# A change to a kernel

A Trainium2 kernel in raw Bass. Each change is traced through the code before it is run; then its result is given, and at the end why.

## The inputs

From the reference program:

~~~python
D_MODEL = 1024
BATCH = 1
SEQ = 512
DEPTH = 2
DEC_BATCH = 1
DEC_SEQ = 32
PAST_LEN = 512
CHUNK = 64
Q_BLOCK = 128
N_EVEN = (DEPTH + 1) // 2
N_ODD = DEPTH // 2
A_WIDTH = D_MODEL // 2
A_QK_DIM = 64
A_V_DIM = 2 * A_QK_DIM
A_HEADS = A_WIDTH // A_V_DIM
B_WIDTH = D_MODEL // 2
B_DK = 128
B_HEADS = B_WIDTH // B_DK
B_DV = B_WIDTH // B_HEADS
C_WIDTH = D_MODEL
C_DK = 128
C_DV = 128
C_HEADS = C_WIDTH // C_DK
CONV_W = 4
D_FF = 2816
EVEN_PROJ = 3 * A_WIDTH + 4 * B_WIDTH
ODD_PROJ = 4 * C_WIDTH + 2 * C_HEADS
NORM_EPS = 1e-6
DIFF_NORM_EPS = 1e-5
kernel_name = 'hybrid_streaming_encoder_step'
~~~

The reference program's inputs, by name, type and shape:

~~~text
x_prompt: float32 [1, 512, 1024]
x_sample: float32 [1, 32, 1024]
cache_attn_k: float32 [1, 1, 512, 4, 2, 64]
cache_attn_v: float32 [1, 1, 512, 4, 128]
state_hgrn: float32 [1, 1, 4, 128, 128]
state_delta: float32 [1, 1, 8, 128, 128]
cache_conv: float32 [1, 1, 3, 3072]
ffn1_norm: float32 [2, 1024]
ffn1_w_in: float32 [2, 1024, 5632]
ffn1_w_out: float32 [2, 2816, 1024]
mix_norm: float32 [2, 1024]
ffn2_norm: float32 [2, 1024]
ffn2_w_in: float32 [2, 1024, 5632]
ffn2_w_out: float32 [2, 2816, 1024]
even_w_in: float32 [1, 1024, 3584]
diff_lambda: float32 [1, 4, 64]
diff_norm: float32 [1, 128]
hgrn_lb_logits: float32 [2, 512]
hgrn_norm: float32 [1, 128]
even_w_out: float32 [1, 1024, 1024]
odd_w_in: float32 [1, 1024, 4112]
conv_w: float32 [1, 4, 3072]
delta_A_log: float32 [1, 8]
delta_dt_bias: float32 [1, 8]
delta_norm: float32 [1, 128]
odd_w_out: float32 [1, 1024, 1024]
final_norm: float32 [1024]
~~~

## The kernel

This version passes the check below. Parts that the changes do not touch are left out, as marked.

~~~python
import math
from contextlib import ExitStack
import numpy as np
import concourse.bass as bass
from concourse import mybir
F32 = mybir.dt.float32
F32R = mybir.dt.float32r
I32 = mybir.dt.int32
ACT = mybir.ActivationFunctionType
ALU = mybir.AluOpType
AX_X = mybir.AxisListType.X
ds = bass.ds
P = 128
D = 1024
KT = D // P
SEQ = 512
DEC = 32
T = SEQ + DEC
TOKENS = (slice(0, 288), slice(288, T))
PCOLS = (slice(224, 512), slice(0, T - 288))
# ... lines 21 to 24 left out
UW = 256
# ... lines 26 to 28 left out
KH = KT // 2
# ... lines 30 to 47 left out
        self.sem = ctx.enter_context(nc.semaphore(name))
        self.credit = credit
    def at(self, count):
        value = count + self.credit
        return max(value, 0) if isinstance(value, int) else value
# ... lines 53 to 56 left out
        self.sem, self.credit = sem, credit
# ... lines 58 to 65 left out
def constants():
# ... lines 67 to 82 left out
    return {
        "c_hmask": hmask.reshape(P, LEVELS * HEADS * 64),
        "c_ident": np.eye(P, dtype=np.float32),
# ... lines 86 to 96 left out
        self.nc, self.at, self.end = nc, start, end
# ... lines 98 to 103 left out
def program(nc, io, stop_after=None):
    with ExitStack() as ctx:
        build(nc, ctx, io)
def build(nc, ctx, io):
# ... lines 108 to 115 left out
    def again(first, count):
        return Later(first.sem, first.credit + count)
    x = sb("x", [P, KT, T])
    raw = [sb(f"raw{s}", [P, KT, UW]) for s in range(2)]
    wh = [sb("wh0", [P, KT, UW], F32R)]
    wl = [sb("wl0", [P, KT, UW], F32R)]
    rstd = sb("rstd", [P, T])
    sq = [sb(f"sq{s}", [P, T]) for s in range(2)]
    ident = sb("ident", [P, P])
    ones = sb("ones", [P, P])
    COLS = 7 * KT + 7 * 24 + 8 + 3
    cols = sb("cols", [P, COLS])
    eps = sb("eps", [P, 2])
    adt = sb("adt", [P, 16])
    lamv = sb("lamv", [P, 8])
    pick = sb("pick", [48, 16], F32R)
    ps = ctx.enter_context(nc.psum_tensor("ps", [P, 8, 512], F32))
    gain = lambda n, m: cols[:, m * 7 + n:m * 7 + n + 1]
    gain_at = lambda n, m: cols[:, ds(m * 7 + n, 1)]
    conv_col = lambda ch, r: cols[:, ds(7 * KT + ch * 7 + r, 1)]
# ... lines 136 to 150 left out
    wh.append(base.buf("wh1", [P, KT, UW], F32R))
    wl.append(base.buf("wl1", [P, KT, UW], F32R))
# ... lines 153 to 156 left out
    xh = base.buf("xh", [P, KT, T], F32R)
    xl = base.buf("xl", [P, KT, T], F32R)
# ... lines 159 to 163 left out
    rows_gain = load.buf("rows_gain", [7, D])
# ... lines 165 to 179 left out
    wsum_first = [w.buf(f"wsum_first{i}", [P, 4, KH, P]) for i, w in enumerate(wsum_at)]
# ... lines 181 to 262 left out
    both = lambda where, name: [where.buf(f"{name}{g}", [P, HEADS, BLK]) for g in range(2)]
# ... lines 264 to 294 left out
    hi_done = sig("hi_done", 2)
    lo_done = sig("lo_done", 2)
    unit_done = sig("unit_done", 2)
    in_loaded = sig("in_loaded")
    in2_loaded = sig("in2_loaded")
    late_loaded = sig("late_loaded")
    vec_loaded = sig("vec_loaded")
    consts_set = sig("consts_set")
    xt_done = sig("xt_done")
    cols_psum = sig("cols_psum")
    cols_ready = sig("cols_ready")
# ... lines 306 to 308 left out
    x_ready = sig("x_ready")
    xh_ready = sig("xh_ready")
    xl_ready = sig("xl_ready")
# ... lines 312 to 316 left out
    gate_psum = sig("gate_psum")
# ... lines 318 to 418 left out
    dl_vt = again(hg_vt, NB + 1)
    dl_kt = again(hg_kt, NB + 1)
# ... lines 421 to 441 left out
    dl_o = again(hg_o, NB + 1)
    dl_oc = again(hg_oc, NB + 1)
    dl_osq = again(hg_osq, NB + 1)
    dl_oss = again(hg_sum, NB + 1)
    dl_ort = again(hg_root, NB + 1)
    dl_orc = again(hg_rec, NB + 1)
    dl_on = again(hg_on, NB + 1)
    dl_ot = again(hg_turn, NB + 1)
    dl_og = again(hg_og, NB + 1)
    dl_hi = again(hg_hi, NB + 1)
    dl_lo = again(hg_lo, NB + 1)
# ... lines 453 to 455 left out
    sm_tables = sig("sm_tables")
    sm_psum = again(cols_psum, 2)
    sm_act = again(xt_done, 8)
    sm_dve = again(cols_ready, 2)
    sm_scaled = again(lam_psum, 1)
# ... lines 461 to 467 stand in the diff
    y_dve = again(an_mul, 4)
    y_stored = again(in2_loaded, 16)
    U_FFN = [0, 19, 20, 41]
    U_EVEN = 1
    U_ODD = 21
# ... lines 473 to 475 left out
        def __init__(self, f, at, kind, pair, s=0, part=0):
# ... lines 477 to 515 left out
    outs_before = [7 * (u.seven // 2) + 3 * u.s for u in sevens] + [7 * (len(sevens) // 2)]
    first_seven = [u[2 * LEAD_PAIRS].seven for u in ffns]
    by_raw = {u.raw: u for units in ffns for u in units}
    plain_of = {raw_index(c): c for c in range(42)}
    def entry(op):
        e = op_entry[op]
# ... lines 522 to 528 stand in the diff
        sp.dma_start(rows_lb[:], io["hgrn_lb_logits"]).then_inc(late_loaded.sem, 16)
        for r, name in enumerate(("diff_norm", "hgrn_norm", "delta_norm")):
            sp.dma_start(rows_g3[r:r + 1, :], io[name]).then_inc(late_loaded.sem, 16)
        sp.dma_start(row_lam[:, 0:256], io["diff_lambda"].rearrange("a r d -> a (r d)")).then_inc(late_loaded.sem, 16)
        sp.dma_start(row_lam[:, 256:264], io["delta_A_log"]).then_inc(late_loaded.sem, 16)
        sp.dma_start(row_lam[:, 264:272], io["delta_dt_bias"]).then_inc(late_loaded.sem, 16)
    def split_hi(act, u, slot, kt=KT):
        act.wait_ge(raw_loaded[slot].sem, raw_loaded[slot].at(8 * (raw_index(u) - slot) + 16))
        act.wait_ge(unit_done.sem, unit_done.at(u - 1))
        if u in whole_after_ring:
            act.wait_ge(op_used.sem, op_used.at(whole_after_ring[u]))
        nc.scalar.activation(wh[slot][:, 0:kt, :], raw[slot][:, 0:kt, :], ACT.Copy).then_inc(hi_done.sem, 1)
    def split_lo(dve, u, slot, kt=KT):
        dve.wait_ge(hi_done.sem, hi_done.at(u + 1))
        nc.vector.tensor_tensor(wl[slot][:, 0:kt, :], raw[slot][:, 0:kt, :], wh[slot][:, 0:kt, :].bitcast(F32),
                                ALU.subtract).then_inc(lo_done.sem, 1)
# ... lines 545 to 547 left out
    def mm3(pe_out, slot, k, c, rh, rl, rk, first, last):
        w_hi = wh[slot][:, k, c * P:(c + 1) * P]
        w_lo = wl[slot][:, k, c * P:(c + 1) * P]
        for a, (w, r) in enumerate(((w_hi, rh), (w_hi, rl), (w_lo, rh))):
            for b in range(2):
                ins = nc.tensor.matmul(ps[:, 2 * pe_out + b, PCOLS[b]], w, r[:, rk, TOKENS[b]],
                                       start=first and a == 0, stop=last and a == 2)
        return ins
    def gain_of(n, m):
# ... lines 557 to 567 stand in the diff
    def feed_dve(dve, n, m):
        dve.wait_ge(xh_ready.sem, xh_ready.at(8 * n + m + 1))
        nc.vector.scalar_tensor_tensor(out=tile(xl, m), in0=tile(x, m), scalar=gain_of(n, m),
                                       in1=tile(xh, m).bitcast(F32), op0=ALU.mult,
                                       op1=ALU.subtract).then_inc(xl_ready.sem, 1)
    def feed_pool(pool, n):
# ... lines 574 to 582 left out
    def stats_pe(pe, n):
        pe.wait_ge(ssq_done.sem, ssq_done.at(8 * (n + 1)))
        for b in range(2):
            ins = nc.tensor.matmul(ps[:, 6 + b, PCOLS[b]], ones[:], ssq[:, TOKENS[b]], start=True, stop=True)
        ins.then_inc(ssq_psum.sem, 1)
    def stats_act(act, n):
        act.wait_ge(ssq_psum.sem, ssq_psum.at(n + 1))
        nc.scalar.activation(two(ssq[:]), halves(3), ACT.Sqrt, scale=1.0 / D, bias=eps[:, 0:1]).then_inc(rms_ready.sem, 1)
# ... lines 591 to 593 left out
    def slot_free(pe, n, slot):
        pe.wait_ge(x_ready.sem, x_ready.at(8 * n + 5 + slot))
# ... lines 596 to 622 left out
    def op_split_hi(act, u, i):
# ... lines 624 to 628 left out
        if op in op_first:
            act.wait_ge(unit_done.sem, unit_done.at(op_first[op]))
# ... lines 631 to 637 left out
        nc.vector.tensor_tensor(lo[:, 0:nk, :], op_source(u, i), hi[:, 0:nk, :].bitcast(F32), ALU.subtract).then_inc(op_lo.sem, 1)
    def block3(pe_out, op, nk, rh, rl, rk, first, last):
        w_hi, w_lo = entry(op)
        for k in range(nk):
            for a, (w, r) in enumerate(((w_hi, rh), (w_hi, rl), (w_lo, rh))):
                for b in range(2):
# ... lines 644 to 664 stand in the diff
            if u.s == 0:
                pe.wait_ge(gate_scaled.sem, gate_scaled.at(2 * LEAD_PAIRS * f + 2 * j + c - 1))
            else:
                if j == 0 and c == 1:
                    pe.wait_ge(rms_ready.sem, rms_ready.at(n + 1))
                    if f == 0:
                        pe.wait_ge(cols_ready.sem, cols_ready.at(2))
                        pe.wait_ge(lam_step.sem, lam_step.at(1))
                if j == 0 and f:
                    slot_free(pe, n, 2 + c)
                pe.wait_ge(h_made.sem, h_made.at(2 * FJ * f + 2 * j + c - 1))
            for h in range(2):
                op = u.op + 2 * c + h
                pe.wait_ge(op_lo.sem, op_lo.at(op + 1))
                block3(2 * u.s + c, op, KH, xh, xl, KH * h, h == 0, h == 1).then_inc(op_used.sem, 1)
    def ffn_seven_pe(pe, u, n):
        f = u.f
        first = u.seven == first_seven[f]
        for i, o in enumerate(S_ORDER):
# ... lines 684 to 687 left out
            if i == 0:
                if first:
# ... lines 690 to 694 left out
            elif i == 1 and not first:
# ... lines 696 to 706 left out
            w_hi, w_lo = entry(op)
            bank = S_BANK[i] + (u.s if S_BANK[i] == 0 else 0)
            for k in range(KH):
                for a, (w, r) in enumerate(((w_hi, 7 + o), (w_hi, o), (w_lo, 7 + o))):
# ... lines 711 to 728 left out
    def ffn_last_pe(pe, u, n):
        f, q = u.f, u.pair
        last_up = ffns[f][u.at - q - 1]
        for i, (c, h) in enumerate(last_blocks(u)):
            op = u.op + i
            pe.wait_ge(op_lo.sem, op_lo.at(op + 1))
            if h == 0:
# ... lines 736 to 742 left out
                else:
                    pe.wait_ge(x_ready.sem, x_ready.at(8 * n + 2 * (q - 2) + c + 1))
# ... lines 745 to 780 left out
    def bop_normed(dve, f, n, k):
        first = 6 if k < KH else 4
        nc.vector.scalar_tensor_tensor(out=bopf[:, first:first + 2, k % KH, :], in0=two(x[:, k, :]), scalar=gain(n, k),
                                       in1=two(rstd[:]), op0=ALU.mult, op1=ALU.mult).then_inc(bop_norm.sem, 1)
    def ffn_lead_act(act, f, n):
# ... lines 786 to 796 left out
        if f == 0:
            act.wait_ge(lam_step.sem, lam_step.at(3))
            nc.scalar.activation(lamv[:, 2:4], lamv[:, 0:2], ACT.Exp).then_inc(lam_exp.sem, 1)
# ... lines 800 to 849 left out
    def ffn_lead_dve(dve, f, n):
        g0, units, c0 = 2 * LEAD_PAIRS * f, ffns[f], U_FFN[f]
        def gate(j, c):
            if j == 0 and c == 0:
                dve.wait_ge(gate_psum.sem, gate_psum.at(f + 1))
            elif j == 0:
                dve.wait_ge(unit_done.sem, unit_done.at(c0 + 1))
# ... lines 857 to 961 left out
    def ffn_last_act(act, u, n, next_unit, final):
# ... lines 963 to 968 left out
        for c in range(2):
            feed_act(act, n, 2 * u.pair + c, c, not final)
# ... lines 971 to 979 left out
    def tail_dve(dve, u):
# ... lines 981 to 984 left out
        elif u.kind == "mid":
            x_update(dve, u, 3)
    def x_update(dve, u, c):
        m = 4 * u.pair + c
        dve.wait_ge(op_used.sem, op_used.at(u.op + c + 1))
        if u.part:
            dve.wait_ge(x_part.sem, x_part.at(part_updates(u, m - 7)))
        nc.vector.scalar_tensor_tensor(out=two(x[:, m, :]), in0=halves(2 + c % 2), scalar=0.5, in1=two(x[:, m, :]),
                                       op0=ALU.mult, op1=ALU.add).then_inc(x_part.sem, 1)
    def ffn_seven_dve(dve, u):
        before, pair, outs, side = ffns[u.f][u.at - 1], u.seven // 2, outs_before[u.seven], u.seven % 2
# ... lines 996 to 1032 left out
            dve.wait_ge(block_out.sem, block_out.at(outs + 4))
            nc.vector.tensor_tensor(sq[0][:], sq[0][:], gbuf[0][:], ALU.mult).then_inc(h_made.sem, 1)
    def ffn_mid_dve(dve, u):
        before, v = ffns[u.f][u.at - 1], ffns[u.f][u.at + 1]
        tail_dve(dve, before)
        weight_sum_dve(dve, v, 0)
# ... lines 1039 to 1048 stand in the diff
        x_update(dve, u, 1)
        op_split_lo(dve, v, 4)
        op_split_lo(dve, v, 5)
        x_update(dve, u, 2)
        op_split_lo(dve, v, 6)
    def ffn_last_dve(dve, u, n, next_unit, final):
        f, q = u.f, u.pair
        before = ffns[f][u.at - 1]
# ... lines 1057 to 1063 left out
        elif next_unit is not None:
            split_lo(dve, next_unit, 0)
        for c in range(2):
# ... lines 1067 to 1069 left out
            nc.vector.scalar_tensor_tensor(out=two(x[:, m, :]), in0=halves(2 * u.s + c), scalar=0.5, in1=two(x[:, m, :]),
                                           op0=ALU.mult, op1=ALU.add).then_inc(x_ready.sem, 1)
        for c in range(2):
            m = 2 * q + c
            if final:
                dve.wait_ge(x_ready.sem, x_ready.at(8 * n + m + 1))
                nc.vector.tensor_scalar(yt[:, m, :], x[:, m, :], gain(6, m), None, ALU.mult).then_inc(y_scaled.sem, 1)
            else:
                feed_dve(dve, n, m)
# ... lines 1079 to 1087 left out
    def out_pe(pe, u0, o, parts, rh, rl, n, src_ready, between=None, jj0=0):
        for jj in range(jj0, 2):
            for q in range(2):
                for i, (k0, k1) in enumerate(parts):
# ... lines 1092 to 1094 left out
                    pe.wait_ge(lo_done.sem, lo_done.at(u + 1))
# ... lines 1096 to 1108 left out
                    for c in range(2):
                        if i == 0:
                            pe.wait_ge(x_ready.sem, x_ready.at(8 * n + 4 * jj + 2 * q + c - 3))
# ... lines 1112 to 1117 left out
                    last.then_inc(unit_done.sem, 1)
    def hgrn_part(pe, slot, rh, rl):
        for b in range(2):
            pe.wait_ge(hg_lo.sem, hg_lo.at(3 if b == 0 else 5))
            for c in range(2):
                for k in range(KT // 2, KT):
                    w_hi, w_lo = wh[slot][:, k, c * P:(c + 1) * P], wl[slot][:, k, c * P:(c + 1) * P]
                    for a, (w, r) in enumerate(((w_hi, rh), (w_hi, rl), (w_lo, rh))):
                        last = nc.tensor.matmul(ps[:, 2 * c + b, PCOLS[b]], w, r[:, k, TOKENS[b]],
                                                start=False, stop=k == KT - 1 and a == 2)
                if b == 1:
                    last.then_inc((res_psum if c == 0 else unit_done).sem, 1)
    def out_act(act, u0, parts, n, end, split_made=False):
        final = end
        def pair(jj, q, end):
# ... lines 1133 to 1136 left out
            for c in range(2):
                feed_act(act, n, 4 * jj + 2 * q + c, c, not final)
# ... lines 1139 to 1141 left out
    def out_dve(dve, u0, o, parts, n, scale, end, split_made=False):
        final = end
        def pair(jj, q, end):
            for i in range(len(parts)):
                step = q * len(parts) + i
                if not (end and q == 1 and i == len(parts) - 1) and not (split_made and jj == 0 and q == 0):
                    split_lo(dve, u0 + 2 * len(parts) * jj + step + 1, (step + 1) % 2, next_kt(parts, i))
            for c in range(2):
# ... lines 1150 to 1152 left out
                else:
                    dve.wait_ge(unit_done.sem, unit_done.at(u0 + len(parts) * (2 * jj + q + 1)))
                nc.vector.scalar_tensor_tensor(out=two(tile(x, m)), in0=halves(2 * q + c), scalar=scale,
                                               in1=two(tile(x, m)), op0=ALU.mult, op1=ALU.add).then_inc(x_ready.sem, 1)
            if final:
                for c in range(2):
                    m = 4 * jj + 2 * q + c
                    dve.wait_ge(x_ready.sem, x_ready.at(8 * n + m + 1))
                    nc.vector.tensor_scalar(yt[:, m, :], x[:, m, :], gain(6, m), None, ALU.mult).then_inc(y_scaled.sem, 1)
            else:
                for c in range(2):
                    feed_dve(dve, n, 4 * jj + 2 * q + c)
# ... lines 1165 to 1167 left out
    def raw_free(sp, index):
        if index < 2:
            return
        if index - 2 in plain_of:
            sp.wait_ge(lo_done.sem, lo_done.at(plain_of[index - 2] + 1))
# ... lines 1173 to 1209 left out
    def even_tile_done(eng, tp):
        if tp % 2 == 0:
            eng.wait_ge(proj_c0.sem, proj_c0.at(tp // 2 + 1))
        else:
            eng.wait_ge(unit_done.sem, unit_done.at(U_EVEN + tp // 2 + 1))
# ... lines 1215 to 1229 left out
    def att_act_steps(act, h):
# ... lines 1231 to 1252 left out
        def first():
# ... lines 1254 to 1256 left out
            nc.scalar.activation(qdec[0:64, 0:DEC], att[0:64, h, SEQ:T], ACT.Copy)
            nc.scalar.activation(qdec[64:P, DEC:2 * DEC], att[64:P, h, SEQ:T], ACT.Copy).then_inc(qd_ready.sem, 1)
# ... lines 1259 to 1267 left out
            for i, dst in enumerate((kd, vd)):
# ... lines 1269 to 1273 left out
        def second():
# ... lines 1275 to 1279 left out
            nc.scalar.activation(att[:, h, 0:SEQ], ps[:, 7, :], ACT.Copy).then_inc(o_copied.sem, 1)
            copy_pt(4)
            act.wait_ge(tr_psum.sem, tr_psum.at(TR * h + TR))
            nc.scalar.activation(att[:, h, SEQ:T], ps[:, 6, 0:DEC], ACT.Copy).then_inc(tr_copied.sem, 1)
            act.wait_ge(tr_copied.sem, tr_copied.at(TR * h + TR))
            act.wait_ge(o_copied.sem, o_copied.at(h + 1))
            nc.scalar.activation(att[:, 4 + h, :], att[:, h, :], ACT.Square).then_inc(an_sq.sem, 1)
        return first, second
    def att_dve_steps(dve, h, evac):
# ... lines 1289 to 1295 left out
        def softmax_in(b):
# ... lines 1297 to 1302 left out
            if b == NB:
                for i, (lo, hi) in enumerate(((0, PAST), (PAST, PAST + DEC))):
# ... lines 1305 to 1319 left out
        def combine(b):
            dve.wait_ge(p_exp.sem, p_exp.at(5 * h + b + 1))
            p, w, c0 = b % 2, width(b), 14 * h + 3 * b
            if b == NB:
                nc.vector.reciprocal(smax[0][0:2 * DEC, 6:7], smax[0][0:2 * DEC, 4:5]).then_inc(comb.sem, 1)
                dve.wait_ge(comb.sem, comb.at(c0 + 1))
                nc.vector.tensor_tensor(smax[0][0:2 * DEC, 7:8], smax[0][0:2 * DEC, 6:7], lamv[0:2 * DEC, 5:6], ALU.mult).then_inc(comb.sem, 1)
# ... lines 1327 to 1331 left out
            nc.vector.tensor_scalar(smax[p][:, 7:8], smax[p][:, 7:8], lamv[:, 4:5], None, ALU.mult).then_inc(comb.sem, 1)
# ... lines 1333 to 1337 left out
        def first(j):
            softmax_in(0)
            vn_copy()
            split_lo(dve, U_EVEN + j + 1, (j + 1) % 2)
# ... lines 1342 to 1349 left out
        def second(j):
            combine(2)
            combine(3)
            split_lo(dve, U_EVEN + j + 1, (j + 1) % 2)
# ... lines 1354 to 1357 left out
        return first, second
    def att_pe_steps(pe, h):
# ... lines 1360 to 1362 left out
        def keys():
            pe.wait_ge(proj_out.sem, proj_out.at(pos(9 if h < 2 else 11) + 1))
            bank6(0)
            for b in range(NB):
                ins = nc.tensor.transpose(ps[:, 6, b * P:(b + 1) * P], ks[:, b * P:(b + 1) * P], ident[:])
            ins.then_inc(tr_psum.sem, 1)
        def vals():
            bank6(1)
            for b in range(NB):
                ins = nc.tensor.transpose(ps[:, 6, b * P:(b + 1) * P], vs[:, b * P:(b + 1) * P], ident[:])
            ins.then_inc(tr_psum.sem, 1)
        def sample_kv():
            bank6(2)
            nc.tensor.transpose(ps[0:DEC, 6, 0:P], ks[:, SEQ:T], ident[:])
            nc.tensor.transpose(ps[0:DEC, 6, P:2 * P], vs[:, SEQ:T], ident[:]).then_inc(tr_psum.sem, 1)
        def past_keys():
            bank6(3)
            pe.wait_ge(pk_loaded.sem, pk_loaded.at(16 * h + 16))
            for b in range(NB):
                ins = nc.tensor.transpose(ps[:, 6, b * P:(b + 1) * P], pks[:, b, :], ident[:])
            ins.then_inc(tr_psum.sem, 1)
        def scores(b):
            pe.wait_ge(biased.sem, biased.at(10 * h + 2 * b))
            if b == NB:
# ... lines 1387 to 1389 left out
                nc.tensor.matmul(ps[0:2 * DEC, 5, 0:DEC], qdec[:], ks[:, SEQ:T], start=True, stop=True).then_inc(sc_psum.sem, 1)
# ... lines 1391 to 1395 left out
        def transpose_p(b):
            pe.wait_ge(p_ready.sem, p_ready.at(5 * h + b + 1))
            bank6(4 + b)
            if b == NB:
                for kb in range(NB):
                    nc.tensor.transpose(ps[:, 6, kb * 2 * DEC:(kb + 1) * 2 * DEC], scd[:, kb * P:(kb + 1) * P], ident[0:64, 0:64])
                nc.tensor.transpose(ps[0:DEC, 6, NB * 2 * DEC:(NB + 1) * 2 * DEC], scd[:, PAST:PAST + DEC],
                                    ident[0:64, 0:64]).then_inc(tr_psum.sem, 1)
                return
            for kb in range(b + 1):
                ins = nc.tensor.transpose(ps[:, 6, kb * P:(kb + 1) * P], sc[b % 2][:, 0, kb * P:(kb + 1) * P], ident[:])
# ... lines 1407 to 1462 left out
    def even_proj_pe(pe, n):
# ... lines 1464 to 1483 left out
        for j in range(14):
            pe.wait_ge(lo_done.sem, lo_done.at(U_EVEN + j + 1))
            for c in range(2):
# ... lines 1487 to 1490 left out
                for q in range(4):
                    for k in (2 * q, 2 * q + 1):
                        if tp == 0:
                            pe.wait_ge(xl_ready.sem, xl_ready.at(8 * n + k + 1))
                        last = mm3(c, j % 2, k, c, xh, xl, k, k == 0, k == KT - 1)
                    if q == 3:
                        last.then_inc((proj_c0 if c == 0 else unit_done).sem, 1)
# ... lines 1498 to 1508 left out
    def even_proj_act(act, n):
# ... lines 1510 to 1514 left out
        for j in range(14):
# ... lines 1516 to 1520 left out
            if j == FIRST + 8:
                act.wait_ge(an_psum.sem, an_psum.at(1))
                nc.scalar.activation(two(an_row), halves(2, 4), ACT.Sqrt, scale=1.0 / P, bias=eps[0:4, 1:2]).then_inc(an_rms.sem, 1)
# ... lines 1524 to 1529 left out
            if j == FIRST + 9:
                for h in range(HEADS):
                    act.wait_ge(an_mul.sem, an_mul.at(h + 1))
                    nc.scalar.activation(mixh[:, h, :], att[:, 8 + h, :], ACT.Copy, scale=lamv[:, 6:7]).then_inc(an_hi.sem, 1)
# ... lines 1534 to 1538 left out
    def even_proj_dve(dve, n):
# ... lines 1540 to 1563 left out
        for h in range(HEADS):
            first, second = att_dve_steps(dve, h, evac)
# ... lines 1566 to 1626 left out
        def bank(self, i, m, rows=None):
# ... lines 1628 to 1636 left out
    def hgrn_pool(pool):
        pool.wait_ge(hg_prep.sem, hg_prep.at(3 + 2 * HEADS))
        pool.wait_ge(att_mixed.sem, att_mixed.at(HEADS))
        pool.wait_ge(unit_done.sem, unit_done.at(U_EVEN + 14))
# ... lines 1641 to 1651 left out
    def hgrn_act(act):
# ... lines 1653 to 1659 left out
        def out(hg):
# ... lines 1661 to 1663 left out
            nc.scalar.activation(hs[hg.a][0:hg.n], hg.rows(), ACT.Square).then_inc(hg_osq.sem, 1)
        def root(hg):
            act.wait_ge(hg_sum.sem, hg_sum.at(hg.turn))
            nc.scalar.activation(hroot[0:hg.n, hg.a, :], hsum[0:hg.n, hg.a, :], ACT.Sqrt, scale=1.0 / P,
                                 bias=eps[0:hg.n, 0:1]).then_inc(hg_root.sem, 1)
# ... lines 1669 to 1689 left out
    def hgrn_dve(dve):
        dve.wait_ge(hg_tables.sem, hg_tables.at(32))
        dve.wait_ge(hg_gate.sem, hg_gate.at(4))
        dve.wait_ge(unit_done.sem, unit_done.at(U_EVEN + 14))
        for hg in hchains:
            nc.vector.tensor_tensor(hq[hg.a][:], hg.tokens(hb, 0), hg.total(0), ALU.mult).then_inc(hg_q0.sem, 1)
        for hg in hchains:
            dve.wait_ge(hg_dg.sem, hg_dg.at(hg.a + 1))
            nc.vector.tensor_tensor(hs[hg.a][0:hg.n, :, 0:hg.n], hg.bank(hg.a, hg.n),
                                    ident[0:hg.n, 0:hg.n].unsqueeze(1).broadcast_to([hg.n, HEADS, hg.n]), ALU.mult).then_inc(hg_s0.sem, 1)
# ... lines 1700 to 1867 left out
    def odd_proj_pe(pe, n):
# ... lines 1869 to 1872 left out
        def tile_part(i, s, c, k0, k1):
            for k in range(k0, k1):
                if i == 0:
                    pe.wait_ge(xl_ready.sem, xl_ready.at(8 * n + k + 1))
# ... lines 1877 to 1909 left out
        for v in range(16):
            s = v % 2
            pe.wait_ge(lo_done.sem, lo_done.at(U_ODD + v + 1))
            for c in range(2):
# ... lines 1914 to 1923 left out
                last.then_inc((proj_c0 if c == 0 else unit_done).sem, 1)
# ... lines 1925 to 2012 left out
    def conv_dve(dve, n):
        def tile_ready(i):
            if i % 2 == 0:
                dve.wait_ge(proj_c0.sem, proj_c0.at(I_ODD // 2 + i // 2 + 1))
            else:
                dve.wait_ge(unit_done.sem, unit_done.at(U_ODD + i // 2 + 1))
        def conv_tile(i):
# ... lines 2020 to 2025 left out
            nc.vector.tensor_tensor(pre[c][:, 6 + SEQ:PADT], flat[:, PAT + SEQ:PAT + T], rstd[:, SEQ:T], ALU.mult).then_inc(proj_out.sem, 1)
# ... lines 2027 to 2080 left out
    def conv_act(act, n):
        def conv_silu(i):
            act.wait_ge(tap.sem, tap.at(3 * i + 3))
            nc.scalar.activation(db[:, i, 0:SEQ], cacc[i % 2][:, 0:SEQ], ACT.Silu)
            nc.scalar.activation(db[:, i, SEQ:T], cacc[i % 2][:, SEQ + 3:SEQ + 3 + DEC], ACT.Silu).then_inc(conv_done.sem, 1)
        def square(i):
            act.wait_ge(conv_done.sem, conv_done.at(i + 1))
            act.wait_ge(l2_psum.sem, l2_psum.at(max(0, i // 2 - 1)))
            nc.scalar.activation(l2q[i % 4][:], db[:, i, :], ACT.Square).then_inc(l2_sq.sem, 1)
        def first_tap(i):
            act.wait_ge(proj_out.sem, proj_out.at(I_ODD + i + 1))
            nc.scalar.activation(cacc[i % 2][:], pre[i % 2][:, 0:PADT - 3], ACT.Copy,
                                 scale=cols[:, 7 * KT + 7 * i:7 * KT + 7 * i + 1]).then_inc(tap0.sem, 1)
# ... lines 2094 to 2096 left out
        def tail_out(r):
# ... lines 2098 to 2100 left out
            act.dma_start(io["conv_prompt"][0, 0, :, D * r:D * r + D], trow[r][0:3, :]).then_inc(tail_stored.sem, 16)
            act.dma_start(io["conv_sample"][0, 0, :, D * r:D * r + D], trow[r][3:6, :]).then_inc(tail_stored.sem, 16)
        for v in range(16):
# ... lines 2104 to 2120 left out
            if v == 10:
                act.wait_ge(l2_psum.sem, l2_psum.at(8))
                nc.scalar.activation(two(l2r), halves(3, 16), ACT.Sqrt, scale=1.0, bias=eps[0:16, 0:1]).then_inc(l2_rt.sem, 1)
# ... lines 2124 to 2163 left out
    def bank(g, i, n, rows=P):
        return ps[0:rows, 4 * g + i, 0:HEADS * n].rearrange("p (h t) -> p h t", h=HEADS)
    ODD_GAIN = cols[:, G3 + 2:G3 + 3]
    def onorm_root(act, dp):
        act.wait_ge(dl_oss.sem, dl_oss.at(dp.e(1)))
        nc.scalar.activation(ort[0:dp.n, dp.b, :], oss[0:dp.n, dp.b, :], ACT.Sqrt, scale=1.0 / P,
                             bias=eps[0:dp.n, 0:1]).then_inc(dl_ort.sem, 1)
# ... lines 2171 to 2304 left out
    def sample_act(act, step):
# ... lines 2306 to 2331 left out
        if step == "o":
            after_psum(act, "o")
            nc.scalar.activation(sO[:], sbank(1, 0), ACT.Copy).then_inc(sm_act.sem, 1)
            nc.scalar.activation(sSq[:], sbank(1, 0), ACT.Square).then_inc(sm_act.sem, 1)
# ... lines 2336 to 2338 left out
        if step == "root":
            after_act(act, "ssc")
            nc.scalar.activation(sSq[:], sSq[:], ACT.Sqrt, scale=1.0 / P, bias=eps[:, 0:1]).then_inc(sm_act.sem, 1)
        if step == "hi":
            after_dve(act, "og")
            nc.scalar.activation(mixh[:, :, SEQ:T], by_head(sO), ACT.Copy, scale=ODD_GAIN).then_inc(sm_act.sem, 1)
# ... lines 2345 to 2354 left out
    def sample_dve(dve, step):
# ... lines 2356 to 2411 left out
        if step == "on":
# ... lines 2413 to 2417 left out
            nc.vector.tensor_tensor(by_head(sO), by_head(sO), dgate[:, :, SEQ:T], ALU.mult).then_inc(sm_dve.sem, 1)
# ... lines 2419 to 2422 left out
    def sample_keys(pool):
        pool.wait_ge(unit_done.sem, unit_done.at(U_ODD + 16))
# ... lines 2425 to 2431 left out
    def delta_act(act, dl, dp):
# ... lines 2433 to 2459 left out
        for l in range(1, dl.levels):
# ... lines 2461 to 2471 left out
            if dp and l == back:
                nc.scalar.activation(touch[:, 0:1], eps[:, 0:1], ACT.Exp)
# ... lines 2474 to 2481 left out
        for g in GROUPS:
            act.wait_ge(dl_oc.sem, dl_oc.at(dl.e(g)))
            act.wait_ge(dl_ks.sem, dl_ks.at(dl.e(g)))
            nc.scalar.activation(dl.rows(1, g), dl.rows(2, g), ACT.Square).then_inc(dl_osq.sem, 1)
    def delta_pool(pool, dl):
# ... lines 2487 to 2499 left out
        eye = ident[0:n, 0:n].unsqueeze(1).broadcast_to([n, HEADS, n])
# ... lines 2501 to 2516 left out
    def delta_dve(dve, dl, dp):
# ... lines 2518 to 2523 left out
        eye = ident[0:n, 0:n].unsqueeze(1).broadcast_to([n, HEADS, n])
# ... lines 2525 to 2592 left out
    def delta_pe(pe, dl, dp):
# ... lines 2594 to 2607 left out
        for g in GROUPS:
            pe.wait_ge(dl_r.sem, dl_r.at(dl.before(g)))
            for h in range(HEADS):
                ins = nc.tensor.transpose(bank(g, 3, P, n)[:, h, :], dl.tokens(2, g)[:, h, :], ident[:])
            ins.then_inc(dl_vt.sem, 1)
        for g in GROUPS:
            pe.wait_ge(dl_vn.sem, dl_vn.at(dl.e(g)))
            for h in range(HEADS):
                ins = nc.tensor.transpose(bank(g, 3, P, n)[:, h, :], dl.tokens(1, g)[:, h, :], ident[:])
            ins.then_inc(dl_kt.sem, 1)
        for g in GROUPS:
            pe.wait_ge(dl_b0.sem, dl_b0.at(dl.e(g)))
            for h in range(HEADS):
                ins = nc.tensor.transpose(bank(g, 0, n, n)[:, h, :], dBl[1][g][0:n, h, 0:n], ident[0:n, 0:n])
            ins.then_inc(dl_z.sem, 1)
        def transpose_x(l, g):
# ... lines 2624 to 2626 left out
            for h in range(HEADS):
                ins = nc.tensor.transpose(bank(g, 2, n, n)[:, h, :], dX[g][0:n, h, 0:n], ident[0:n, 0:n])
# ... lines 2629 to 2698 left out
    def odd_act(act, n):
        gates_act(act)
        conv_act(act, n)
        act.wait_ge(tail_stored.sem, tail_stored.at(96))
        act.wait_ge(l2_done.sem, l2_done.at(16))
        act.wait_ge(unit_done.sem, unit_done.at(U_ODD + 16))
# ... lines 2705 to 2718 left out
        last = DBlock(NB - 1)
# ... lines 2720 to 2731 left out
        last = DBlock(NB - 1)
# ... lines 2733 to 2739 left out
    def odd_pool(pool):
# ... lines 2741 to 2759 left out
        nc.gpsimd.tensor_copy(wh[1][:], raw[1][:]).then_inc(hi_done.sem, 1)
        pool.wait_ge(hi_done.sem, hi_done.at(u + 1))
        nc.gpsimd.tensor_tensor(wl[1][:], raw[1][:], wh[1][:].bitcast(F32), ALU.subtract).then_inc(lo_done.sem, 1)
# ... lines 2763 to 2769 left out
    def odd_out_first(pe):
        last, u0, n = DBlock(NB - 1), U_ODD + 16, 5
        def tile_half(q, c, b):
            for k in range(KT):
                w_hi, w_lo = wh[q][:, k, c * P:(c + 1) * P], wl[q][:, k, c * P:(c + 1) * P]
                for a, (w, r) in enumerate(((w_hi, mixh), (w_hi, dlo), (w_lo, mixh))):
                    ins = nc.tensor.matmul(ps[:, 2 * (2 * q + c) + b, PCOLS[b]], w, r[:, k, TOKENS[b]],
# ... lines 2777 to 2779 left out
        for q in range(2):
            pe.wait_ge(lo_done.sem, lo_done.at(u0 + q + 1))
            pe.wait_ge(dl_v.sem, dl_v.at(last.e(q)))
            pe.wait_ge(dl_s.sem, dl_s.at(last.e(q)))
            for c in range(2):
                pe.wait_ge(x_ready.sem, x_ready.at(8 * n + 2 * q + c - 3))
# ... lines 2786 to 2790 left out
        for q in range(2):
            pe.wait_ge(dl_oc.sem, dl_oc.at(last.e(q)))
            pe.wait_ge(dl_og.sem, dl_og.at(last.e(q)))
            pe.wait_ge(dl_lo.sem, dl_lo.at(2 * NB))
            after_dve(pe, "lo")
            for c in range(2):
# ... lines 2797 to 2811 stand in the diff
            s = 1 + m % 3
            for b in range(NB):
                nc.tensor.transpose(ps[:, 2 * s, b * P:(b + 1) * P], xnat[:, b, m * P:(m + 1) * P], ident[:])
            nc.tensor.transpose(ps[:, 2 * s + 1, 0:DEC], xnat_dec[:, m * P:(m + 1) * P],
                                ident[0:DEC, 0:DEC]).then_inc(xt_done.sem, 1)
    def late_pe(pe):
        pe.wait_ge(late_loaded.sem, late_loaded.at(16 * LATE))
        pe.wait_ge(consts_set.sem, consts_set.at(1))
        pe.wait_ge(rms_ready.sem, rms_ready.at(1))
        pe.wait_ge(cols_ready.sem, cols_ready.at(1))
        for m in range(24):
            nc.tensor.transpose(ps[:, 6, 7 * (KT + m):7 * (KT + m) + 7], rows_conv[:, m * P:(m + 1) * P], ident[0:7, 0:7])
        for m in range(4):
            nc.tensor.transpose(ps[:, 6, LB + 2 * m:LB + 2 * m + 2], rows_lb[:, m * P:(m + 1) * P], ident[0:2, 0:2])
# ... lines 2826 to 2847 stand in the diff
        dve.wait_ge(lam_psum.sem, lam_psum.at(1))
        nc.vector.tensor_copy(adt[:], ps[:, 7, 256:272])
        nc.vector.tensor_copy(lam_all[:], ps[:, 7, 0:256]).then_inc(lam_step.sem, 1)
        dve.wait_ge(lam_step.sem, lam_step.at(1))
        lam_v = lam_all[:].rearrange("p (a b c) -> p a b c", a=2, b=2)
        nc.vector.tensor_tensor(lam_prod[:], lam_v[:, :, 0, :], lam_v[:, :, 1, :], ALU.mult).then_inc(lam_step.sem, 1)
        dve.wait_ge(lam_step.sem, lam_step.at(2))
        nc.vector.reduce_sum(lamv[:, 0:2], lam_prod[:], AX_X).then_inc(lam_step.sem, 1)
    def lam_dve(dve):
        dve.wait_ge(lam_exp.sem, lam_exp.at(1))
        dve.wait_ge(cols_ready.sem, cols_ready.at(2))
        nc.vector.tensor_scalar(lamv[:, 4:5], lamv[:, 3:4], lamv[:, 2:3], -LAM_INIT, ALU.subtract, ALU.add).then_inc(lam_step.sem, 1)
        dve.wait_ge(lam_step.sem, lam_step.at(4))
        nc.vector.memset(lamv[0:DEC, 5:6], 1.0)
        nc.vector.tensor_copy(lamv[DEC:2 * DEC, 5:6], lamv[DEC:2 * DEC, 4:5]).then_inc(lam_step.sem, 1)
        nc.vector.tensor_scalar(lamv[:, 6:7], cols[:, G3:G3 + 1], 1.0 - LAM_INIT, None, ALU.mult).then_inc(lam_step.sem, 1)
# ... lines 2864 to 2866 left out
    def output_pe(pe, n):
        def rows(b, r):
            for m in range(KT):
                ins = nc.tensor.transpose(ps[0:r, 2 * (b % 3) + m // 4, (m % 4) * P:(m % 4 + 1) * P],
                                          yt[:, m, b * P:b * P + r], ident[:])
# ... lines 2872 to 2892 left out
    def output_act(act, n):
        act.wait_ge(ssq_psum.sem, ssq_psum.at(n + 1))
        nc.scalar.activation(ycol[:, 0:NB], ps[:, 6, 0:NB], ACT.Sqrt, scale=1.0 / D, bias=eps[:, 0:1])
        nc.scalar.activation(ycol[0:DEC, NB:NB + 1], ps[0:DEC, 6, NB:NB + 1], ACT.Sqrt, scale=1.0 / D,
                             bias=eps[0:DEC, 0:1]).then_inc(rms_ready.sem, 1)
        act.wait_ge(rstd_ready.sem, rstd_ready.at(n + 1))
        for i, (b, r) in enumerate(YB[0::2]):
# ... lines 2900 to 2908 left out
    def output_sp(sp):
        for i, (b, r) in enumerate(YB[1::2]):
# ... lines 2911 to 2914 left out
    def _(sp):
        xp = io["x_prompt"][0].rearrange("(b p) d -> p b d", p=P)
        sp.dma_start(xnat_dec[:], io["x_sample"][0]).then_inc(in_loaded.sem, 16)
        sp.dma_start(xnat[:, :, 0:D // 2], xp[:, :, 0:D // 2]).then_inc(in_loaded.sem, 16)
# ... lines 2919 to 2923 left out
        for j, unit in enumerate(EVEN_ORDER):
# ... lines 2925 to 2927 left out
        stream_ffn(sp, 2, io["ffn1_w_in"][1], io["ffn1_w_out"][1])
        stream_plain(sp, U_ODD, io["odd_w_in"][0], 8)
        stream_plain(sp, U_ODD + 16, io["odd_w_out"][0], 2)
        stream_ffn(sp, 3, io["ffn2_w_in"][1], io["ffn2_w_out"][1])
        output_sp(sp)
    @block.scalar
# ... lines 2934 to 2949 stand in the diff
        out_act(act, U_EVEN + 14, PLAIN_PARTS, 2, False)
        ffn_act(act, 1, 2, U_FFN[2])
        ffn_act(act, 2, 3, U_ODD)
        odd_act(act, 4)
        out_act(act, U_ODD + 16, PLAIN_PARTS, 5, False, True)
        ffn_act(act, 3, 5)
# ... lines 2956 to 2973 left out
    def _(dve):
        for s in (lo_done, gate_scaled, h_made, proj_out):
            s.credit_by(dve)
        nc.vector.memset(eps[:, 0:1], NORM_EPS)
        nc.vector.memset(eps[:, 1:2], DIFF_EPS)
        nc.vector.memset(ones[:], 1.0).then_inc(consts_set.sem, 1)
# ... lines 2980 to 2991 left out
    def _(pe):
        for s in (unit_done,):
# ... lines 2994 to 3006 left out
OUTPUTS = (
    ("y_prompt", (1, SEQ, D)), ("y_sample", (1, DEC, D)),
    ("k_prompt", (1, 1, SEQ, HEADS, 2, 64)), ("v_prompt", (1, 1, SEQ, HEADS, P)),
# ... lines 3010 to 3018 left out
    io = {name: nc.dram_tensor(name, a.shape, mybir.dt.from_np(a.dtype), kind="ExternalInput").ap()
          for name, a in arrays.items()}
# ... lines 3021 to 3024 left out
~~~

## The check

Each version is built for the chip and then run in the instruction-level simulator with its race detector on. The run must end, and the outputs must be finite and agree with the reference within bounds. A version can fail by a data race, a semaphore race, a deadlock, NaN or inf, wrong values, a read of memory that it has not written, or a refusal by the build. The simulator fills memory that was never written with NaN and refuses most reads of bytes that still belong to an earlier tile. The race detector takes semaphore waits and drains, with what follows from them, as order. Queue order serves between TensorE's matmuls and transposes, except in the row-tile case below; on another engine it does not order a compute instruction's write after an earlier compute instruction's read, whatever the distance. It also counts as data races, when nothing orders them, two engines on one PSUM bank and 32-partition quadrant, reads included; two matmuls from different row tiles of one tiling mode into one bank and quadrant; and two Pool instructions in which different Q7 cores both read or both write the same 16 partitions, the cores being counted from each operand's start partition. A wait on an engine's compute instruction covers its earlier compute instructions. Most reads of SBUF or PSUM bytes last written under another tensor's name are refused, padding included.

## Change 1, to the kernel above

~~~diff
--- before.py
+++ after.py
@@ -461,7 +461,7 @@
     sm_packed = again(lam_exp, 1)
     tail_psum = again(an_wide, 4)
     tail_copied = again(an_hi, 4)
-    tail_stored = again(in_loaded, 32)
+    tail_stored = again(in_loaded, 48)
     y_scaled = again(an_inv, 3)
     y_psum = again(an_psum, 1)
     y_act = again(an_rms, 1)
@@ -522,7 +522,7 @@
         flat = lambda w: w[e // 4][:].rearrange("p k n -> p (k n)")[:, (e % 4) * KH * P:(e % 4 + 1) * KH * P]
         block = lambda w: flat(w).rearrange("p (k n) -> p k n", n=P)
         return block(wh), block(wl)
-    VECS, LATE = 8, 9
+    VECS, LATE = 4, 9
     def late_vectors(sp):
         sp.dma_start(rows_conv[0:4, :], io["conv_w"][0]).then_inc(late_loaded.sem, 16)
         sp.dma_start(rows_conv[4:7, :], io["cache_conv"][0, 0]).then_inc(late_loaded.sem, 16)
@@ -557,11 +557,13 @@
         return gain(n, m) if isinstance(m, int) else gain_at(n, m)
     def tile(buf, m):
         return buf[:, m, :] if isinstance(m, int) else buf[:, ds(m, 1), :].rearrange("p a t -> p (a t)")
-    def feed_act(act, n, m, par, products=True):
+    def feed_act(act, n, m, par, products=True, squares=True):
         act.wait_ge(x_ready.sem, x_ready.at(8 * n + m + 1))
         set_apart(act)
         if products:
             nc.scalar.activation(tile(xh, m), tile(x, m), ACT.Copy, scale=gain_of(n, m)).then_inc(xh_ready.sem, 1)
+        if not squares:
+            return
         act.wait_ge(ssq_done.sem, ssq_done.at(8 * n + m - 1))
         set_apart(act)
         nc.scalar.activation(sq[par][:], tile(x, m), ACT.Square).then_inc(sq_ready.sem, 1)
@@ -644,21 +646,45 @@
                     ins = nc.tensor.matmul(ps[:, 2 * pe_out + b, PCOLS[b]], w[:, k, :], r[:, rk + k, TOKENS[b]],
                                            start=first and k == 0 and a == 0, stop=last and k == nk - 1 and a == 2)
         return ins
+    def first_whole_pe(pe):
+        w_hi, w_lo = wh[0], wl[0]
+        def product(c, k, w, r, first, last):
+            for b in range(2):
+                ins = nc.tensor.matmul(ps[:, 2 * c + b, PCOLS[b]], w[:, k, c * P:(c + 1) * P], r[:, k, TOKENS[b]],
+                                       start=first, stop=last)
+            return ins
+        pe.wait_ge(hi_done.sem, hi_done.at(1))
+        for k in range(KT):
+            pe.wait_ge(xh_ready.sem, xh_ready.at(k + 1))
+            for c in range(2):
+                product(c, k, w_hi, xh, k == 0, False)
+        for k in range(KT):
+            pe.wait_ge(xl_ready.sem, xl_ready.at(k + 1))
+            for c in range(2):
+                product(c, k, w_hi, xl, False, False)
+        pe.wait_ge(lo_done.sem, lo_done.at(1))
+        for c in range(2):
+            for k in range(KT):
+                last = product(c, k, w_lo, xh, False, k == KT - 1)
+            last.then_inc((gate_psum if c == 0 else unit_done).sem, 1)
+            if c == 0:
+                stats_pe(pe, 0)
+        late_pe(pe)
     def ffn_whole_pe(pe, u, n):
+        if u.f == 0:
+            first_whole_pe(pe)
+            return
         c0 = U_FFN[u.f]
         pe.wait_ge(lo_done.sem, lo_done.at(c0 + 1))
         for c in range(2):
-            if u.f:
-                slot_free(pe, n, c)
+            slot_free(pe, n, c)
             for k in range(KT):
                 if c == 0:
                     pe.wait_ge(xl_ready.sem, xl_ready.at(8 * n + k + 1))
                 last = mm3(c, 0, k, c, xh, xl, k, k == 0, k == KT - 1)
             last.then_inc((gate_psum if c == 0 else unit_done).sem, 1)
-            if c == (1 if u.f == 0 else 0):
+            if c == 0:
                 stats_pe(pe, n)
-                if u.f == 0:
-                    late_pe(pe)
     def ffn_plain_pe(pe, u, n):
         f, j = u.f, u.pair
         for c in range(2):
@@ -1039,10 +1065,10 @@
         op_split_lo(dve, v, 0)
         weight_sum_dve(dve, v, 1)
         op_split_lo(dve, v, 1)
+        x_update(dve, u, 0)
         weight_sum_dve(dve, v, 2)
         weight_sum_dve(dve, v, 3)
         hidden_lo(dve, before, 0, 1)
-        x_update(dve, u, 0)
         op_split_lo(dve, v, 2)
         hidden_lo(dve, before, 1, 2)
         op_split_lo(dve, v, 3)
@@ -2797,15 +2823,13 @@
                 ins = tile_half(q, c, 1)
                 ins.then_inc((res_psum if c == 0 else unit_done).sem, 1)
     def load_pe(pe):
-        pe.wait_ge(vec_loaded.sem, vec_loaded.at(16 * VECS))
+        pe.wait_ge(in_loaded.sem, in_loaded.at(48))
         for m in range(KT):
-            ins = nc.tensor.transpose(ps[:, 6, 7 * m:7 * m + 7], rows_gain[:, m * P:(m + 1) * P], ident[0:7, 0:7])
-        ins.then_inc(cols_psum.sem, 1)
-        for m in range(KT):
-            if m == 0:
-                pe.wait_ge(in_loaded.sem, in_loaded.at(32))
             if m == 2:
-                pe.wait_ge(cols_ready.sem, cols_ready.at(1))
+                pe.wait_ge(vec_loaded.sem, vec_loaded.at(16 * VECS))
+                for g in range(KT):
+                    ins = nc.tensor.transpose(ps[:, 0, 7 * g:7 * g + 7], rows_gain[:, g * P:(g + 1) * P], ident[0:7, 0:7])
+                ins.then_inc(cols_psum.sem, 1)
             if m == KT // 2:
                 pe.wait_ge(in2_loaded.sem, in2_loaded.at(16))
             pe.wait_ge(x_ready.sem, x_ready.at(m - 2))
@@ -2826,22 +2850,24 @@
         nc.tensor.transpose(ps[:, 6, G3:G3 + 3], rows_g3[:], ident[0:3, 0:3]).then_inc(cols_psum.sem, 1)
         nc.tensor.matmul(ps[:, 7, 0:272], ones[0:1, :], row_lam[:], start=True, stop=True).then_inc(lam_psum.sem, 1)
     def load_dve(dve):
-        dve.wait_ge(cols_psum.sem, cols_psum.at(1))
-        nc.vector.tensor_copy(cols[:, 0:7 * KT], ps[:, 6, 0:7 * KT]).then_inc(cols_ready.sem, 1)
-        nc.vector.tensor_copy(pick[0:32, :], ident[0:32, 0:16])
-        nc.vector.tensor_copy(pick[32:48, :], ident[32:48, 32:48])
-        for m in range(KT):
+        def turned(m):
             dve.wait_ge(xt_done.sem, xt_done.at(m + 1))
             s = 1 + m % 3
             nc.vector.tensor_copy(x[:, m, 0:SEQ], ps[:, 2 * s, :])
             nc.vector.tensor_copy(x[:, m, SEQ:T], ps[:, 2 * s + 1, 0:DEC]).then_inc(x_ready.sem, 1)
-            if m == KT // 2:
-                split_lo(dve, 0, 0)
-            if m:
-                if m == 1:
-                    dve.wait_ge(cols_ready.sem, cols_ready.at(1))
-                feed_dve(dve, 0, m - 1)
+        turned(0)
+        turned(1)
+        dve.wait_ge(cols_psum.sem, cols_psum.at(1))
+        nc.vector.tensor_copy(cols[:, 0:7 * KT], ps[:, 0, 0:7 * KT]).then_inc(cols_ready.sem, 1)
+        nc.vector.tensor_copy(pick[0:32, :], ident[0:32, 0:16])
+        nc.vector.tensor_copy(pick[32:48, :], ident[32:48, 32:48])
+        dve.wait_ge(cols_ready.sem, cols_ready.at(1))
+        for m in range(2, KT):
+            turned(m)
+            feed_dve(dve, 0, m - 2)
+        feed_dve(dve, 0, KT - 2)
         feed_dve(dve, 0, KT - 1)
+        split_lo(dve, 0, 0)
     def late_dve(dve):
         dve.wait_ge(cols_psum.sem, cols_psum.at(2))
         nc.vector.tensor_copy(cols[:, 7 * KT:COLS], ps[:, 6, 7 * KT:COLS]).then_inc(cols_ready.sem, 1)
@@ -2934,16 +2960,19 @@
     def _(act):
         for s in (hi_done, tap0):
             s.credit_by(act)
-        act.dma_start(ident[:], io["c_ident"]).then_inc(vec_loaded.sem, 16)
-        for l in range(2):
-            for r, name in enumerate(("ffn1_norm", "mix_norm", "ffn2_norm")):
-                act.dma_start(rows_gain[3 * l + r:3 * l + r + 1, :], io[name][l:l + 1, :]).then_inc(vec_loaded.sem, 16)
+        act.dma_start(ident[:], io["c_ident"]).then_inc(in_loaded.sem, 16)
+        for r, name in enumerate(("ffn1_norm", "mix_norm", "ffn2_norm")):
+            act.dma_start(rows_gain[r:r + 4:3, :], io[name]).then_inc(vec_loaded.sem, 16)
         act.dma_start(rows_gain[6:7, :], io["final_norm"].rearrange("(a n) -> a n", a=1)).then_inc(vec_loaded.sem, 16)
+        act.wait_ge(consts_set.sem, consts_set.at(1))
+        nc.scalar.activation(lamv[:, 7:8], eps[:, 0:1], ACT.Square)
         act.wait_ge(cols_ready.sem, cols_ready.at(1))
         for m in range(KT):
-            if m == KT // 2:
+            if m == 3:
                 split_hi(act, 0, 0)
-            feed_act(act, 0, m, m % 2)
+            feed_act(act, 0, m, m % 2, squares=m < 2)
+        for m in range(2, KT):
+            feed_act(act, 0, m, m % 2, products=False)
         ffn_act(act, 0, 0, U_EVEN)
         even_proj_act(act, 1)
         hgrn_act(act)
~~~

### Trace

**Step 1. The diff, hunk by hunk.**
- `tail_stored`: base over `in_loaded` 32 → 48.
- `VECS`: 8 → 4, the count of `vec_loaded` DMAs.
- `feed_act`: gains `squares`; can stop after the `xh` product.
- `first_whole_pe`: new order of the first unit's matmuls into `ps` banks 0 to 3; waits on `hi_done`, `xh_ready`, `xl_ready`, `lo_done`. `ffn_whole_pe` calls it for `f == 0`; `stats_pe` moves to c == 0.
- `ffn_mid_dve`: `x_update(dve, u, 0)` moves above two weight sums and `hidden_lo(dve, before, 0, 1)`.
- `load_pe`: waits `in_loaded` 48; gain transposes go to bank 0 at m == 2; the `cols_ready` wait goes.
- `load_dve`: two x tiles first, then `cols` from bank 0, then `turned(m)` with `feed_dve(m - 2)`; `split_lo` last.
- ACT block: `ident` counts on `in_loaded`; three two-row gain DMAs; a warming Square into `lamv[:, 7:8]`; `split_hi` at m == 3; squares for m ≥ 2 deferred.

**Step 2. DMA counts.** `in_loaded` now gets `xnat_dec`, the first half of `xnat`, and `ident`: 3 × 16 = 48, a full total, so all three have landed whichever queue ends first. `again(in_loaded, 48)` matches. `vec_loaded` gets 3 + 1 = 4 DMAs, 64 = 16 × 4. The slice `r:r + 4:3` is rows r and r + 3, matching the old rows 3l + r for l = 0, 1. With r = 0..2 and row 6 all seven rows are written. Other bases over `vec_loaded`, if any, are left out.

**Step 3. Gain transposes in bank 0.** Is bank 0 free? Input tiles use `s = 1 + m % 3`, banks 2/3, 4/5, 6/7. So bank 0 is used by no tile. The DVE copy follows `cols_psum.at(1)`. The later bank 0 matmul follows `xh_ready` 1, which ACT gives only after `cols_ready` 1, the increment on that copy. Bank 0 closes.

**Step 4. Warm-up Square.** `eps` is set before the `ones` memset that increments `consts_set`, and a wait on it covers the earlier memsets. `lamv` has 8 columns, so column 7 is in range; the printed lines use 0 to 6.

**Step 5. Deferred squares.** The products for m = 0..7 need only `x_ready` m + 1. `sq[par]` for m = 2 waits `ssq_done.at(1)`, as before, and m alternates the two buffers. DVE's products never wait for squares, so no cycle appears from `stats_pe` waiting for `ssq_done` 8. Its banks 6/7 were last read by DVE for m = 5, and `stats_pe` runs after `xl_ready` 8, given after all `turned` calls. That closes too.

**Step 6. Banks 2 and 3 in `first_whole_pe`.** `product(1, 0, ...)` writes `ps[:, 2 * c + b]` = banks 2 and 3 with `start=True`. What is still in them? Tiles with m % 3 == 0 sit there: m = 0, 3, 6. The last, m = 6, holds x columns in bank 2 and decode columns in bank 3 until DVE runs `turned(6)`, which increments `x_ready` to 7.

What PE has waited for:
- `load_pe` m = 6: `x_ready.at(4)`.
- `load_pe` m = 7: `x_ready.at(5)`, so tiles 0 to 4 are read.
- `first_whole_pe`: `hi_done.at(1)`, then `xh_ready.at(1)` for k = 0.

`hi_done` 1 comes from `split_hi` at ACT's m == 3, before the product of tile 3. ACT has then waited `x_ready` 3 at most. `xh_ready` 1 needs `x_ready` 1. Neither reaches 7.

**Step 7. Could an indirect order close it?** `split_hi` waits `raw_loaded`, a DMA of weights; `unit_done.at(-1)` is no order with DVE's tile 6. The first raw loads are issued in left-out lines, but `raw_free` returns at once for index < 2. The removed code reached c = 1 only after c = 0 had waited `xl_ready` 1 to 8; `xl_ready` 8 is on DVE behind `turned(7)`. That wait went with the reorder: now c = 1 is inside the first k loop, and `xl_ready` is waited only in the second loop.

**Step 8. Timing by hand.** DVE: `turned(4)`, `feed_dve(2)` needs `xh_ready` 3; `turned(5)`, `feed_dve(3)` needs `xh_ready` 4. ACT gives `xh_ready` 4 only after issuing `split_hi`. So `turned(6)` stands behind the product of tile 3, while PE may begin once `split_hi` is done. PE's transposes of tiles 6 and 7 need only `x_ready` 5, so they can be finished by then. The k = 0, c = 1 matmul therefore readily overwrites tile 6 before DVE reads it. The Trainium skill's PSUM page says a TensorE write and a VectorE read on one bank and quadrant with no semaphore between them is a collision, and a `start` matmul overwrites the data as well. Both accesses cover all 128 partitions.

**Step 9. Would waiting in the loop save it later?** For k = 6, `xh_ready.at(7)` implies `x_ready` 7, but k = 0 to 5 have already written banks 2/3. The order comes too late.

**Step 10. Accumulation itself.** Over each bank: first write k == 0 `start`, then hi·xl, then lo·xh with `stop` at k == 7. The sum is the same set of three products. `wl[0]` is awaited by `lo_done` 1 and `split_lo` runs last on DVE without depending on PE's products. No deadlock here.

**Step 11. `x_update` moved.** It waits `op_used.at(u.op + 1)`. Whether PE's first mid block needs `hidden_lo(before, 0, 1)`, now later, rests on left-out lines. If it did, DVE would block, but only well after the load phase.

**Step 12. Weighing.** The bank 2/3 write against DVE's read of tile 6 is unordered on every schedule and comes in the opening phase, ahead of the possible stall of step 11. Wrong x values would follow from the same overwrite, but the detector should report the unordered accesses first. The forecast is a data race on PSUM.

Verdict before the run: it fails with a data race (chance of passing: 4 in 100).

### Result

The version failed with a data race.

~~~text
PsumBankConflict: PSUM bank conflict (core 0): DVE READ(ps) and the earlier PE WRITE(ps) both use PSUM bank 2, partitions 0-31, and nothing orders them: the earlier instruction is PE instruction #59 and engine DVE is only synchronized with PE instructions through #43.
Prior Instruction I-11848 :  PE Matmult out=[dt.float32@ps_set+1248:[[4096, 128], [1, 288]]] in=[dt.float32r@xh_53_set+1088:[[4352, 128], [1, 288]], dt.float32r@wh0_set+640:[[2048, 128], [1, 128]]] start_tensor_calc=False stop_tensor_calc=False tile_size=(128, 128) tile_position=(0, 0) 
Current Instruction I-6104 : DVE TensorCopy wait:S[xt_done]>=7 out=[dt.float32@x_set+3264:[[4352, 128], [1, 512]]] in=[dt.float32@ps_set+1024:[[4096, 128], [1, 512]]] 
~~~

## Trying a fix

Step 6 found it: the PE matmult at `ps_set+1248` is bank 2, k = 2, c = 1, and the DVE copy waiting `xt_done` 7 is tile 6. `first_whole_pe` has to wait `x_ready` 7 before its first c = 1 product; c = 0 can start early.

~~~diff
--- before.py
+++ after.py
@@ -658,4 +658,6 @@
             pe.wait_ge(xh_ready.sem, xh_ready.at(k + 1))
             for c in range(2):
+                if k == 0 and c == 1:
+                    pe.wait_ge(x_ready.sem, x_ready.at(7))
                 product(c, k, w_hi, xh, k == 0, False)
         for k in range(KT):
~~~

`x_ready` 7 is raised by the second copy of `turned(6)`, so both reads of banks 2 and 3 precede the first c = 1 write. DVE reaches it through transposes already issued and `xh_ready` 4, neither needing these products, so no cycle arises. Banks 0, 1, 6 and 7 are ordered already. The remaining risk is the moved `x_update`, whose PE side is left out, and any unseen user of the changed counts. Chance of passing: 82 in 100.

The patched version passed the check.

The pass confirms that `x_ready` 7 closes the fault without a deadlock, and that the moved `x_update` and changed counts do not fail the check; the patched version was not run on a chip. It cures the fault and keeps the change, but gives up some overlap: c = 0 products from k = 1 on also queue behind tile 6's copy. A separate c = 0 loop ahead of the wait would spare those for k = 1 to 5 (not run).

## Why change 1 failed

The deciding rule is in the Trainium skill's PSUM page: two engines on one bank and quadrant need a semaphore order. Before the change, c = 0 waited `xl_ready` up to 8 before c = 1 began, and that count lies behind every x copy on DVE. A chip can be harmed (not run): if the two accesses meet in time, the page gives a collision error and mostly wrong data for the reader; if the k = 0 `start` write comes first, it overwrites columns 224 to 511 of tile 6 in bank 2 and its decode columns in bank 3.

The trace in hindsight. Steps 6 and 7 decided it, and both hold: they listed PE's waits up to `x_ready.at(5)` and named the order lost through `xl_ready` 8. Step 8's early matmul was borne out, though the detector reported a later product of the same loop, with k = 2 instead of k = 0. Step 8 overstates one point: the page's collision needs both accesses at the same time, which a missing semaphore only allows. Step 11's doubt about the moved `x_update` rested on left-out lines; the patched version keeps that move and passed, so it does not block in the simulator. The patched version also keeps the DMA counts, bank 0 gains, warm-up Square and deferred squares of steps 2 to 5.

To carry over. When a matmul loop is reordered so that a second output tile starts earlier, list which waits stood before its first write and check that an order still covers the last access, read or write, by another engine to each PSUM bank and quadrant it takes over.
